# A change to a kernel

A Trainium2 kernel in raw Bass. Each change is traced through the code before it is run; then its result is given, and at the end why.

## The inputs

From the reference program:

~~~python
D_MODEL = 1024
BATCH = 1
SEQ = 512
DEPTH = 2
N_MEM = 256
HEAD_DIM = 64
N_MEM_HEADS = 4
MEM_WIDTH = N_MEM_HEADS * HEAD_DIM
CONV_WIDTH = D_MODEL - MEM_WIDTH
CONV_K = 3
N_Q_HEADS = CONV_WIDTH // HEAD_DIM
N_KV_HEADS = 4
GROUP = N_Q_HEADS // N_KV_HEADS
Q_WIDTH = N_Q_HEADS * HEAD_DIM
KV_WIDTH = N_KV_HEADS * HEAD_DIM
A_PROJ = 3 * CONV_WIDTH + MEM_WIDTH
B_PROJ = Q_WIDTH + MEM_WIDTH
WINDOW = 128
BLOCK = 128
REL_BUCKETS = 32
REL_MAX_DIST = 128
D_FF = ((8 * D_MODEL + 3 * 256 - 1) // (3 * 256)) * 256
N_A = DEPTH // 2
N_B = DEPTH - N_A
EPS = 1e-5
DEPTH_2 = 1
NSA_HEADS = 8
NSA_KV_GROUPS = 2
NSA_HEAD_DIM = 64
NSA_WIDTH = NSA_HEADS * NSA_HEAD_DIM
NSA_KV_WIDTH = NSA_KV_GROUPS * NSA_HEAD_DIM
CMP_LEN = 32
CMP_STRIDE = 16
CMP_HIDDEN = 256
SEL_BLOCK = 64
SEL_TOPN = 16
WINDOW_2 = 512
Q_BLOCK = 128
ROPE_THETA = 500000.0
ROPE_DIM = NSA_HEAD_DIM // 4
RET_HEADS = 4
RET_QK_DIM = 128
RET_V_DIM = 256
RET_QK_WIDTH = RET_HEADS * RET_QK_DIM
RET_CHUNK = 128
def setup_inputs(seed=0):
    out = dict(first_inputs(seed))
    for name, value in second_inputs(seed + 1).items():
        if name != "x":
            out[name + "_2"] = value
    return out
def setup_inputs(seed=0):
    import zlib
    import numpy as np
    out = dict(_drawn_inputs(seed))
    spreads = {}
    factors = {'kv_norm': 4.045,
     'b_sinks': 6.336,
     'mem_norm': 7.334,
     'b_nsa_gate_2': 8.0,
     'cmp_pe_k_2': 64.0,
     'cmp_pe_v_2': 8.0}
    for name, (base, spread) in spreads.items():
        noise = np.random.default_rng([zlib.crc32(name.encode()), seed]).standard_normal(out[name].shape)
        drawn = base * np.exp(spread * noise) if base else spread * noise
        out[name] = __import__('jax').numpy.asarray(drawn.astype(out[name].dtype))
    for name, factor in factors.items():
        out[name] = (out[name] * factor).astype(out[name].dtype)
    return out
~~~

## The kernel

This version passes the check below. Parts that the changes do not touch are left out, as marked.

~~~python
import math
import concourse.bass as bass
import numpy as np
from concourse import mybir
F32 = mybir.dt.float32
R32 = mybir.dt.float32r
BF16 = mybir.dt.bfloat16
ACT = mybir.ActivationFunctionType
ALU = mybir.AluOpType
AX = mybir.AxisListType
P = 128
S = 512
# ... lines 13 to 15 left out
HD = 64
# ... lines 17 to 20 left out
CT = 6
RAW = 4
SLOT = HALF * P
SCALE = HD ** -0.5
# ... lines 25 to 51 left out
N_RET = 195
N_ZN = 211
# ... lines 54 to 68 left out
GH = 4
# ... lines 70 to 76 left out
def build(nc, a, out):
    K1 = 1024
    ROW = 2 * K1
# ... lines 80 to 82 left out
    main = [(base + ROW - 1) // ROW * ROW]
    first_row = main[0]
    g0 = (limit - 2 * FT * ROW) // ROW * ROW
    rest = [g0 + 2 * FT * ROW]
    def at(name, shape, dtype, offset):
        return nc.alloc_sbuf_tensor_at(name, shape, dtype, offset=offset)
# ... lines 89 to 93 left out
    x = sb(main, "x", [P, KT, S])
    a_hi = sb(main, "a_hi", [P, KT, S], R32)
    a_lo = sb(main, "a_lo", [P, KT, S], R32)
    raw = sb(main, "raw", [P, RAW, SLOT])
    w_hi = sb(main, "w_hi", [P, 2, SLOT], R32)
    w_lo = sb(main, "w_lo", [P, 2, SLOT], R32)
    tmp_at = main[0]
    tmp = sb(main, "tmp", [P, 4, S])
    rstd = sb(main, "rstd", [P, S])
    diag_at = main[0]
    diag_hi = sb(main, "diag_hi", [P, TB, P], R32)
    acc_at = main[0]
    acc = sb(main, "acc", [P, S])
    mk1_at = main[0]
    mk1 = sb(main, "mk1", [P, 2, NMEM])
    mv1 = sb(main, "mv1", [P, 2, NMEM])
    acc2 = sb(main, "acc2", [P, S])
    ahead = sb(main, "ahead", [P, S], BF16)
    ones_r = sb(main, "ones_r", [P, P], R32)
    w2 = sb(main, "w2", [P, 2, 2, HD])
    ident = sb(main, "ident", [P, P])
    masks = sb(main, "masks", [P, P + TB * NCMP], BF16)
    vc = sb(main, "vc", [P, 2, HD])
    ones = sb(lead, "ones", [P, P])
# ... lines 118 to 125 left out
    rs_hi = sb(rest, "rs_hi", [P, TB], R32)
    rs_lo = sb(rest, "rs_lo", [P, TB], R32)
# ... lines 128 to 138 left out
    assert lead[0] <= first_row and main[0] <= g0 and rest[0] <= limit, (lead, main, g0, rest, limit)
    diag_lo = at("diag_lo", [P, TB, P], R32, acc_at)
    sq = at("sq", [P, 2, S], F32, tmp_at)
    sq2 = at("sq2", [P, 2, S], F32, tmp_at + 4096)
    g_hi = at("g_hi", [P, FT, S], R32, g0)
    g_lo = at("g_lo", [P, FT, S], R32, g0 + FT * 2 * K1)
    y_hi = at("y_hi", [P, KT, S], R32, g0)
    y_lo = at("y_lo", [P, KT, S], R32, g0 + 16 * K1)
    memx = at("memx", [P, KT, NMEM], F32, g0 + 32 * K1)
    mem_hi = at("mem_hi", [P, KT, NMEM], R32, g0 + 40 * K1)
    mem_lo = at("mem_lo", [P, KT, NMEM], R32, g0 + 48 * K1)
# ... lines 150 to 161 left out
    third_hi = at("third_hi", [P, KT * P], R32, g0 + 4 * K1)
    third_lo = at("third_lo", [P, KT * P], R32, g0 + 8 * K1)
    kv_hi = at("kv_hi", [P, KT, S], R32, g0)
    kv_lo = at("kv_lo", [P, KT, S], R32, g0 + 16 * K1)
# ... lines 166 to 173 left out
    pT_sw = [at("pT_sw0", [P, 2, GROUP * P], F32, g0 + 54 * K1), at("pT_sw1", [P, 2, GROUP * P], F32, diag_at)]
    bias = at("bias", [P, 12, 256], F32, g0 + 74 * K1)
    ym_hi = at("ym_hi", [P, 2, S], R32, tmp_at)
    ym_lo = at("ym_lo", [P, 2, S], R32, tmp_at + 4 * K1)
    t2 = at("t2", [P, 2, S], F32, mk1_at)
    pT_n = at("pT_n", [P, TB, GH * P], F32, tmp_at)
# ... lines 180 to 185 stand in the diff
    rot_r = at("rot_r", [P, 2, S], F32, g0 + 28 * K1)
    vs = at("vs", [P, TB, P], F32, g0 + 32 * K1)
    vw = at("vw", [P, TB, P], F32, g0 + 34 * K1)
    rope_r = at("rope_r", [P, 2, S], F32, g0 + 36 * K1)
    kcr = at("kcr", [P, S], F32, g0 + 40 * K1)
    vcr = at("vcr", [P, S], F32, g0 + 42 * K1)
    oa = at("oa", [P, GH, S], F32, g0 + 40 * K1)
# ... lines 193 to 195 left out
    p_c = at("p_c", [P, 2, GH * 2, 2, NCMP], F32, g0 + 48 * K1)
    pT_c = at("pT_c", [P, GH * P], F32, g0 + 52 * K1)
# ... lines 198 to 201 left out
    ya_hi = at("ya_hi", [P, GH, S], R32, g0)
    ya_lo = at("ya_lo", [P, GH, S], R32, g0 + 8 * K1)
# ... lines 204 to 214 left out
    yb_hi = at("yb_hi", [P, KT, S], R32, g0 + 56 * K1)
    yb_lo = at("yb_lo", [P, KT, S], R32, g0 + 72 * K1)
    mg_hi = at("mg_hi", [P, KT, S], R32, g0)
    mg_lo = at("mg_lo", [P, KT, S], R32, g0 + 32 * K1)
    last_hi = at("last_hi", [P, 2, KT * P], R32, g0 + 72 * K1)
    last_lo = at("last_lo", [P, 2, KT * P], R32, g0 + 80 * K1)
# ... lines 221 to 224 left out
    ps = nc.alloc_psum_tensor("ps", [P, 8, S], F32)
    def sem(name):
        return nc.alloc_semaphore(name)
# ... lines 228 to 334 left out
    cm_step = sem("cm_step")
    cm_exp = sem("cm_exp")
    cm_probs = sem("cm_probs")
    cm_turned = sem("cm_turned")
    cm_pT = sem("cm_pT")
    ns_scores = sem("ns_scores")
    ahead_in = sem("ahead_in")
    ns_max = sem("ns_max")
    ns_exp = sem("ns_exp")
    ns_den = sem("ns_den")
    ns_probs_d = sem("ns_probs_d")
    ns_probs_a = sem("ns_probs_a")
    ns_turned = sem("ns_turned")
    ns_pTd = sem("ns_pTd")
    ns_pTa = sem("ns_pTa")
    ns_pv = sem("ns_pv")
# ... lines 351 to 374 left out
        keys = 256 if b else P
# ... lines 376 to 380 left out
        bank, at = SW_PLACE[s][g]
# ... lines 382 to 386 left out
    SW_AT = {N_KV1 + u if u < TB else N_OUT1 + u - TB: u for u in range(NSW)}
    mem_out_bank = (2, 1)
    def late_width(n):
        return len(FIRST_TILES) * P if N_OUT1 <= n < N_OUT2 else len(LATE_TILES) * P if N_OUT2 <= n < N_FFN1 else KT * P
    NS = 16
    NS_FIRST, RT_FIRST = N_RET, N_ZN + 1
    RET_TURNS = {**{RT_FIRST + 2 + h: h for h in range(RH - 1)}, RT_FIRST + 6: RH - 1}
    def ns_unit(u):
        return u // 4, u % 4 // 2, u % 2, (u // 4 + 1) * P
    def short(n):
        return N_MA <= n < N_ZR and (n - N_MA) % 2 == 1
    def width(n):
        return GW * KT if n == N_GATE else GH * P if N_MA <= n < N_ZR and (n - N_MA) % 2 else KT * P
    ROPE = {N_SECOND: (0, kcr[:]), **{N_SECOND + 4 + t: (0, qn[:, t, :]) for t in range(GH)},
            N_SECOND + 8: (0, ks[:]), N_SECOND + 9: (0, kw[:])}
    for h in range(RH):
        ROPE[N_RET + 4 * h] = (1, qr[:, h, :])
        ROPE[N_RET + 4 * h + 1] = (1, kr[:, h, :])
# ... lines 405 to 451 left out
    with nc.Block() as block:
        @block.sync
        def _(sp):
            def load(n, slot, src, w):
                sp.wait_ge(w_lo_ready, n - (RAW - 1))
                sp.dma_start(raw[:, slot, 0:w], src).then_inc(raw_in[slot], 16)
# ... lines 458 to 475 left out
            for dst, src in ((w2, "cmp_w2"), (masks, "masks")):
                sp.dma_start(dst[:], a[src]).then_inc(small2_in, 16)
# ... lines 478 to 518 left out
            with sp.Fori(0, (N_ZR - N_MA) // RAW, 1) as i:
                for j in (0, 2):
                    load(i * RAW + (N_MA + j), (N_MA + j) % RAW, a["w8b"][i * 2 + (B_MA + j // 2)], KT * P)
                    load(i * RAW + (N_MA + j + 1), (N_MA + j + 1) % RAW, a["w_nsa_o"][i * 2 + j // 2], GH * P)
# ... lines 523 to 525 left out
            sp.wait_ge(zl_ready, GH + KT)
# ... lines 527 to 534 left out
        def _(pool):
# ... lines 536 to 593 left out
            for i, n in enumerate(m for t in range(N_SECOND, N_END) for m in handled(t) if m in ROPE):
# ... lines 595 to 625 left out
        def _(act):
            act.dma_start(x[:, 0, :], a["xT"][:, 0, :]).then_inc(x_in[0], 16)
            def split(n, w, slot=None, raw_slot=None, count=None):
                slot = n % 2 if slot is None else slot
                raw_slot = n % RAW if raw_slot is None else raw_slot
                act.wait_ge(raw_in[raw_slot], 16 * (n // RAW + 1) if count is None else count)
                if not isinstance(n, int) or n >= 2:
                    act.wait_ge(blk_done, n - 1)
                act.activation(w_hi[:, slot, 0:w], raw[:, raw_slot, 0:w], ACT.Copy)\
                    .then_inc(w_hi_ready, 1)
            def square(v, k, slot, src, cols=S, first=False):
# ... lines 637 to 641 left out
                act.activation(sq[:, slot, 0:cols], src, ACT.Square).then_inc(sq_ready, 1)
            def operand(k, g):
                act.activation(a_hi[:, k, :], x[:, k, :], ACT.Copy, scale=gains[:, g, bass.ds(k, 1)])\
                    .then_inc(a_hi_ready, 1)
            def spread(v, dst, cols=S):
                act.wait_ge(norm_spread, spreads(v) + 1)
                act.activation(dst, ps[:, stat_bank, 0:cols], ACT.Copy).then_inc(rstd_ready, 1)
# ... lines 649 to 671 left out
            def mem_evac(layer, t, r):
# ... lines 673 to 676 left out
                act.activation(pT[:, r, 1, :], ps[:, 7, :], ACT.Copy).then_inc(mem_pT1, 1)
            def mem_out(layer, t):
                act.wait_ge(mem_pv, 2 * layer + t + 1)
                dst = ym_hi[:, t, :] if layer else y_hi[:, CT + t, :]
                act.activation(dst, ps[:, mem_out_bank[layer], :], ACT.Copy).then_inc(ym_hi_ready, 1)
            act.wait_ge(ones_ready, 1)
            act.activation(half[:], ones[:, 0:TB], ACT.Copy, scale=-0.5).then_inc(half_ready, 1)
            mid = KT * P // 2
            def first_half(n):
                act.wait_ge(first_in[n], 16)
                act.activation(w_hi[:, n, 0:mid], raw[:, n, 0:mid], ACT.Copy).then_inc(first_hi, 1)
            def second_half(n):
                act.wait_ge(raw_in[n], 16)
                act.activation(w_hi[:, n, mid:KT * P], raw[:, n, mid:KT * P], ACT.Copy).then_inc(w_hi_ready, 1)
# ... lines 691 to 701 left out
            act.activation(third_hi[:], raw[:, 2, 0:KT * P], ACT.Copy).then_inc(w_hi_ready, 1)
# ... lines 703 to 712 left out
            def conv_out(i):
                act.wait_ge(conv_step, 5 * i + 5)
                act.activation(y_hi[:, i, :], y_s[:], ACT.Copy).then_inc(yc_hi_ready, 1)
            for n in range(N_QM0, N_OUT0 + 1):
# ... lines 717 to 727 left out
                if n in (1, 2):
                    act.wait_ge(mem_in, 16)
                    for k in range((n - 1) * KT // 2, n * KT // 2):
                        act.activation(mem_hi[:, k, :], memx[:, k, :], ACT.Copy,
                                       scale=gains[:, G_MEM, k:k + 1]).then_inc(mem_hi_ready, 1)
                if n == 4:
                    act.wait_ge(table_mm, 1)
                    act.activation(table[:], ps[0:12, 6, 0:NREL], ACT.Copy, scale=-1.0).then_inc(table_ready, 1)
                    act.wait_ge(small_in, 16 * 4)
                    act.activation(sinks[:], sinks[:], ACT.Copy, scale=-1.0).then_inc(sinks_ready, 1)
# ... lines 738 to 748 left out
            def out_phase(n0, v, g):
                for n in range(n0 + 1, n0 + KT + 1):
                    if n + 1 == N_FFN1:
                        act.wait_ge(raw_in[N_FFN1 % RAW], 16 * (N_FFN1 // RAW + 1))
                        act.wait_ge(blk_done, N_FFN1 - 1)
                        act.activation(w_hi[:, N_FFN1 % 2, 0:mid], raw[:, N_FFN1 % RAW, 0:mid], ACT.Copy)\
                            .then_inc(first_hi, 1)
                        act.activation(w_hi[:, N_FFN1 % 2, mid:KT * P], raw[:, N_FFN1 % RAW, mid:KT * P], ACT.Copy)\
# ... lines 757 to 760 left out
            def ffn(layer, n0, v, q0, r0):
                def body(i, first=False, last=False):
                    for j in range(2):
# ... lines 764 to 767 left out
                        count = (i + (r0 + 1 + j)) * 16
                        m = i * 2 + j
                        if first and j == 0:
                            split(n + 2, w, 0, 2, count)
                            spread(v, rstd[:])
                            split(n + 3, w, 1, 3, count)
                        act.wait_ge(lin_read, q + 1)
                        act.activation(tmp[:, 2 * j, :], tmp[:, 2 * j, :], ACT.Silu).then_inc(silu_ready, 1)
                        if not (first and j == 0):
                            split(n + 2, w, 0, (2 * j + 2) % 4, count)
                        act.wait_ge(gu_ready, p + 1)
                        act.activation(g_hi[:, m, :], tmp[:, 2 * j + 1, :], ACT.Copy).then_inc(g_hi_ready, 1)
                        if not (first and j == 0):
                            split(n + 3, w, 1, (2 * j + 3) % 4, count)
# ... lines 782 to 785 left out
            def down(n0, q0, v, g, r0):
                def body(i, first=False, last=False):
                    for j in range(2):
                        n = i * 4 + (n0 + 2 * j)
                        w = KT * P if last and j else SLOT
                        count = (i + (r0 + 1 + (1 if j else 0))) * 16
                        split(n + 2, w, 0, (2 * j + 2) % 4, count)
                        residual(i * 2 + j, i * 2 + (q0 + j), v, g, j, first=first)
                        split(n + 3, w, 1, (2 * j + 3) % 4, count)
# ... lines 795 to 802 left out
            for k in range(KT):
                act.activation(kv_hi[:, k, :], x[:, k, :], ACT.Copy, scale=gains[:, G_KV, k:k + 1])\
# ... lines 805 to 813 left out
            def sw_evac(u, s):
# ... lines 815 to 818 left out
                act.activation(pT_sw[s][:, 0:tiles, :], ps[:, 6:6 + tiles, 0:GROUP * P], ACT.Copy)\
                    .then_inc(sw_pT, 1)
            def sw_out(u):
                hp, b, _, _ = sw_unit(u)
                act.wait_ge(sw_pv, u + 1)
                act.activation(y_hi[:, GROUP * hp:GROUP * hp + GROUP, b * P:(b + 1) * P],
                               ps[:, 1, 0:GROUP * P].rearrange("p (g t) -> p g t", g=GROUP),
                               ACT.Copy).then_inc(ys_hi_ready, 1)
# ... lines 827 to 854 left out
            act.dma_start(rope_r[:], a["rope"][1]).then_inc(rope_in, 16)
            def ns_exps(u):
                keys = ns_unit(u)[3]
                for j in range(GH):
                    act.wait_ge(ns_max, GH * u + j + 1)
                    act.activation(p_n[:, u % 2, j, 0:keys], p_n[:, u % 2, j, 0:keys], ACT.Exp,
                                   bias=nmx[:, u % 2, j:j + 1], scale=-1.0, accum_out=den[:, u % 2, j:j + 1])\
                        .then_inc(ns_exp, 1)
            def ns_normalise(u):
                keys = ns_unit(u)[3]
                act.wait_ge(ns_den, 2 * u + 2)
                act.wait_ge(ns_exp, GH * u + GH)
                for j in (2, 3):
                    act.activation(p_n[:, u % 2, j, 0:keys], p_n[:, u % 2, j, 0:keys], ACT.Copy,
                                   scale=den[:, u % 2, j:j + 1]).then_inc(ns_probs_a, 1)
            def ns_evac(u, js):
                b, jp, br, keys = ns_unit(u)
                if u:
                    act.wait_ge(ns_pv, u)
                for j in js:
                    act.wait_ge(ns_turned, GH * u + j + 1)
                    act.activation(pT_n[:, 0:b + 1, j * P:(j + 1) * P],
                                   ps[:, 6 + j % 2, 0:keys].rearrange("p (c t) -> p c t", t=P), ACT.Copy)\
                        .then_inc(ns_pTa, 1)
            def ns_out(u):
                b, jp, br, keys = ns_unit(u)
                if jp and br:
                    act.wait_ge(ns_pv, u + 1)
                    act.activation(oa[:, :, b * P:(b + 1) * P],
                                   ps[:, 1, :].rearrange("p (j t) -> p j t", j=GH), ACT.Copy)\
                        .then_inc(oa_ready, 1)
            def ret_keys(h):
# ... lines 887 to 890 left out
                act.activation(k_tok[:], ps[:, 3, 0:(TB - 1) * P].rearrange("p (j d) -> p j d", d=P), ACT.Copy,
                               scale=k_decay[:, h:h + 1]).then_inc(rt_kt, 1)
            def ret_evac(h):
                act.wait_ge(rt_turned, 2 * h + 2)
                act.activation(ob[h // 2][:, h % 2 * 2 + 1, :], ps[:, 7, :], ACT.Copy).then_inc(rt_ob1, 1)
            def gate_split():
# ... lines 897 to 899 left out
                act.activation(by_tile[:, :, 0, :],
                               raw[:, N_GATE % RAW, 0:GW * KT].rearrange("p (k c) -> p k c", k=KT), ACT.Copy)\
                    .then_inc(w_hi_ready, 1)
            def last_split(n):
                act.wait_ge(raw_in[n % RAW], 16 * (n // RAW + 1))
                act.wait_ge(blk_done, N_FIN)
                act.activation(last_hi[:, n % 2], raw[:, n % RAW, 0:KT * P], ACT.Copy).then_inc(w_hi_ready, 1)
# ... lines 907 to 910 left out
            def rounded(i, src, dst):
                act.wait_ge(prod_ready, i + 1)
                act.activation(dst, src, ACT.Copy).then_inc(zh_ready, 1)
# ... lines 914 to 932 left out
            for n in range(N_SECOND, N_END):
                if NS_FIRST < n <= NS_FIRST + NS:
                    ns_evac(n - 1 - NS_FIRST, (1,))
                if NS_FIRST + 2 <= n <= NS_FIRST + NS:
                    ns_out(n - 2 - NS_FIRST)
# ... lines 938 to 948 left out
                if NS_FIRST < n <= NS_FIRST + NS:
                    ns_evac(n - 1 - NS_FIRST, (2, 3))
                if n == NS_FIRST + NS:
                    ns_out(NS - 1)
                if n == N_SECOND + 3:
                    spread(V_LAST, rstd[:])
                if n in (N_SECOND + 4, N_SECOND + 5):
                    for m in on_tensor(n):
                        act.wait_ge(turn_mm, turned_before(m)[1] + 1)
                        act.activation(TURN[m], ps[:, turn_bank(m), :].rearrange("p (b f) -> p b f", b=TB),
                                       ACT.Copy).then_inc(turn_ready, 1)
                if n == N_SECOND + 8:
                    act.wait_ge(cmp_hidden, 1)
                    for i in range(2):
                        rows = slice(HD * i, HD * i + 2 * NCMP)
# ... lines 964 to 968 left out
                        .then_inc(gate_ready, 1)
                if NS_FIRST <= n < NS_FIRST + NS:
                    ns_exps(n - NS_FIRST)
                if n == NS_FIRST:
                    ns_normalise(0)
                    act.wait_ge(cm_step, 5)
                    act.activation(p_c[:], p_c[:], ACT.Exp).then_inc(cm_exp, 1)
                if NS_FIRST < n < NS_FIRST + NS:
                    ns_normalise(n - NS_FIRST)
                if n == RT_FIRST - 1:
                    act.wait_ge(ns_turned, GH * NS)
                    act.dma_start(decay[:], a["decay"]).then_inc(decay_in, 16)
                if n in RET_TURNS:
                    ret_evac(RET_TURNS[n])
                if RT_FIRST <= n < RT_FIRST + RH:
                    ret_keys(n - RT_FIRST)
            act.wait_ge(zl_ready, GH + 2 * KT)
# ... lines 986 to 991 left out
        def _(dve):
            def split(n, w, slot=None, raw_slot=None):
# ... lines 994 to 996 left out
                dve.tensor_tensor(w_lo[:, slot, 0:w], raw[:, raw_slot, 0:w],
                                  w_hi[:, slot, 0:w].bitcast(F32), ALU.subtract).then_inc(w_lo_ready, 1)
            def operand(k, g, count):
                dve.wait_ge(a_hi_ready, count)
                dve.scalar_tensor_tensor(a_lo[:, k, :], x[:, k, :], gains[:, g, bass.ds(k, 1)],
                                         a_hi[:, k, :].bitcast(F32), ALU.mult, ALU.subtract)\
# ... lines 1003 to 1007 left out
            def diagonal(v, tiles=TB, rs=rs):
# ... lines 1009 to 1013 left out
                dve.tensor_tensor(rs_lo[:, 0:tiles], rs[:, 0:tiles], rs_hi[:, 0:tiles].bitcast(F32), ALU.subtract)\
# ... lines 1015 to 1050 left out
            def mem_out(layer, t):
                dve.wait_ge(ym_hi_ready, 2 * layer + t + 1)
                hi, lo = (ym_hi[:, t, :], ym_lo[:, t, :]) if layer else (y_hi[:, CT + t, :], y_lo[:, CT + t, :])
                dve.tensor_tensor(lo, ps[:, mem_out_bank[layer], :], hi.bitcast(F32), ALU.subtract)\
                    .then_inc(ym_lo_ready, 1)
            mid = KT * P // 2
            def first_half(n):
                dve.wait_ge(first_hi, n + 1)
                dve.tensor_tensor(w_lo[:, n, 0:mid], raw[:, n, 0:mid], w_hi[:, n, 0:mid].bitcast(F32),
                                  ALU.subtract).then_inc(first_lo, 1)
            def second_half(n):
                dve.wait_ge(w_hi_ready, n + 1)
                dve.tensor_tensor(w_lo[:, n, mid:KT * P], raw[:, n, mid:KT * P],
                                  w_hi[:, n, mid:KT * P].bitcast(F32), ALU.subtract).then_inc(w_lo_ready, 1)
# ... lines 1065 to 1068 left out
            def mem_low(k):
                dve.wait_ge(mem_hi_ready, k + 1)
                dve.scalar_tensor_tensor(mem_lo[:, k, :], memx[:, k, :], gains[:, G_MEM, k:k + 1],
                                         mem_hi[:, k, :].bitcast(F32), ALU.mult, ALU.subtract)\
# ... lines 1073 to 1082 left out
            dve.tensor_tensor(third_lo[:], raw[:, 2, 0:KT * P], third_hi[:].bitcast(F32), ALU.subtract)                .then_inc(w_lo_ready, 1)
# ... lines 1084 to 1088 left out
            def conv_low(i):
                dve.wait_ge(yc_hi_ready, i + 1)
                dve.tensor_tensor(y_lo[:, i, :], y_s[:], y_hi[:, i, :].bitcast(F32), ALU.subtract)\
# ... lines 1092 to 1126 left out
            def mem_keys():
                dve.wait_ge(norm_pow, V_MEM + 1)
                dve.wait_ge(blk_done, N_MEMKV + 4)
                for c, bank in enumerate(MEM_BANKS[0]):
                    for half in range(2):
                        cols = slice(half * NMEM, (half + 1) * NMEM)
                        dve.tensor_scalar(mem_k[:, c, cols], ps[:, bank, cols], rs[:, c:c + 1], None, ALU.mult)\
                            .then_inc(lin_read, 1)
            def mem_values():
                dve.wait_ge(blk_done, N_CONV)
                for c, bank in enumerate(MEM_BANKS[1]):
                    for half, mv in enumerate((mv0, mv1)):
# ... lines 1139 to 1193 left out
            def out_phase(n0, g, count):
                for m in range(KT):
                    residual(m, n0 + m, out_bank(n0 + m))
                    operand(m, g, count + m + 1)
                    split(n0 + m + 2, late_width(n0 + m + 2))
            def ffn(layer, n0, v, q0):
                def body(i, first=False, last=False):
                    for j in range(2):
# ... lines 1202 to 1221 left out
                        dve.tensor_tensor(g_lo[:, m, :], tmp[:, 2 * j + 1, :],
                                          g_hi[:, m, :].bitcast(F32), ALU.subtract)\
# ... lines 1224 to 1231 left out
            def down(n0, g, count):
                def body(i, last=False):
                    for j in range(2):
# ... lines 1235 to 1239 left out
                        operand(m, g, i * 2 + (count + j + 1))
# ... lines 1241 to 1250 left out
            for k in range(KT):
                dve.wait_ge(kv_hi_ready, k + 1)
                dve.scalar_tensor_tensor(kv_lo[:, k, :], x[:, k, :], gains[:, G_KV, k:k + 1],
                                         kv_hi[:, k, :].bitcast(F32), ALU.mult, ALU.subtract)\
# ... lines 1255 to 1282 left out
            def sw_out(u):
                hp, b, _, _ = sw_unit(u)
                dve.wait_ge(ys_hi_ready, u + 1)
                dve.tensor_tensor(y_lo[:, GROUP * hp:GROUP * hp + GROUP, b * P:(b + 1) * P],
                                  ps[:, 1, 0:GROUP * P].rearrange("p (g t) -> p g t", g=GROUP),
                                  y_hi[:, GROUP * hp:GROUP * hp + GROUP, b * P:(b + 1) * P].bitcast(F32),
                                  ALU.subtract).then_inc(ys_lo_ready, 1)
# ... lines 1290 to 1340 left out
            for m in range(KT):
# ... lines 1342 to 1346 left out
                if m == KT - 2:
                    slot, src = N_FFN1 % 2, N_FFN1 % RAW
                    dve.wait_ge(first_hi, 3)
                    dve.tensor_tensor(w_lo[:, slot, 0:mid], raw[:, src, 0:mid], w_hi[:, slot, 0:mid].bitcast(F32),
                                      ALU.subtract).then_inc(first_lo, 1)
                    dve.wait_ge(w_hi_ready, N_FFN1 + 1)
                    dve.tensor_tensor(w_lo[:, slot, mid:KT * P], raw[:, src, mid:KT * P],
                                      w_hi[:, slot, mid:KT * P].bitcast(F32), ALU.subtract).then_inc(w_lo_ready, 1)
# ... lines 1355 to 1360 left out
            def rotate(n):
                kind, i = ROPE[n][0], turned_before(n)[0]
                dve.wait_ge(rope_in, 16 * 2)
                if kind:
# ... lines 1365 to 1367 left out
                    src, sin, dst = strip_of(n), rope_r[:, 1, :], rot_r[:, i % 2, :]
                    dve.tensor_tensor(dst[0:HD], src[HD:P], sin[HD:P], ALU.mult)
                    dve.tensor_tensor(dst[HD:P], src[0:HD], sin[0:HD], ALU.mult).then_inc(rope_sin, 1)
# ... lines 1371 to 1378 left out
            def gate_split():
                by_tile = w_hi[:, N_GATE % 2, 0:2 * GW * KT].rearrange("p (k h c) -> p k h c", k=KT, h=2)
                dve.wait_ge(w_hi_ready, N_GATE + 1)
                dve.tensor_tensor(by_tile[:, :, 1, :],
                                  raw[:, N_GATE % RAW, 0:GW * KT].rearrange("p (k c) -> p k c", k=KT),
                                  by_tile[:, :, 0, :].bitcast(F32), ALU.subtract).then_inc(w_lo_ready, 1)
# ... lines 1385 to 1388 left out
            def windows_of(i, g, odd):
# ... lines 1390 to 1394 left out
                of, to = slice(HD * g, HD * g + HD), slice(HD * odd, HD * odd + HD)
                half = CSTRIDE // 2
                rows = (kcr, vcr)[i][of]
                src = bass.AP(tensor=rows.tensor, offset=rows.offset + odd,
                              ap=[rows.ap[0], [CSTRIDE, 2], [2, half], [CSTRIDE, NCMP]])
                place = pe2[of, i, odd].rearrange("p (w l) -> p w l", w=2).unsqueeze(3)\
                    .to_broadcast([HD, 2, half, NCMP])
                dve.tensor_tensor(windows[i][to].rearrange("p (w l) c -> p w l c", w=2)
                                  [:, :, :, g * NCMP:(g + 1) * NCMP], src, place, ALU.add)\
                    .then_inc(windows_ready, 1)
            def cmp_maxima():
                nm = nm32[:].rearrange("p (h k) -> p h k", h=2)
                for h, bank in enumerate((1, 7)):
# ... lines 1408 to 1413 left out
                for h, bank in enumerate((1, 7)):
# ... lines 1415 to 1418 left out
            def cmp_weights():
# ... lines 1420 to 1428 left out
                w = d32[:].rearrange("p (b j g) -> p b j g", b=TB, j=GH)
                gates = gate_n[:].rearrange("p b (g j r) -> p b j g r", g=2, j=GH)[:, :, :, :, 0]
# ... lines 1431 to 1436 left out
            def ns_maxima(u):
                keys = ns_unit(u)[3]
# ... lines 1439 to 1441 left out
                if u >= 2:
                    dve.wait_ge(ns_turned, GH * (u - 1))
                for j in range(GH):
# ... lines 1445 to 1447 left out
            def ns_normalise(u):
                b, jp, br, keys = ns_unit(u)
                dve.wait_ge(ns_exp, GH * u + GH)
                dve.reciprocal(den[:, u % 2, :], den[:, u % 2, :]).then_inc(ns_den, 1)
                dve.wait_ge(ns_den, 2 * u + 1)
                dve.wait_ge(gate_ready, 1)
                gates = gate_n[:, b, :].rearrange("p (g j r) -> p g j r", g=2, j=GH)
                by_group = den[:, u % 2, :].rearrange("p (g j) -> p g j", g=2)
                dve.tensor_tensor(by_group, by_group, gates[:, :, 2 * jp:2 * jp + 2, 1 + br], ALU.mult)\
                    .then_inc(ns_den, 1)
                dve.wait_ge(ns_den, 2 * u + 2)
                dve.tensor_tensor(p_n[:, u % 2, 0:2, 0:keys], p_n[:, u % 2, 0:2, 0:keys],
                                  den[:, u % 2, 0:2].unsqueeze(2).to_broadcast([P, 2, keys]), ALU.mult)\
                    .then_inc(ns_probs_d, 1)
            def ns_evac(u):
                b, jp, br, keys = ns_unit(u)
                if u:
                    dve.wait_ge(ns_pv, u)
                dve.wait_ge(ns_turned, GH * u + 1)
                dve.tensor_copy(pT_n[:, 0:b + 1, 0:P], ps[:, 6, 0:keys].rearrange("p (c t) -> p c t", t=P))\
                    .then_inc(ns_pTd, 1)
            def cmp_evac(u):
                if ns_unit(u)[2]:
# ... lines 1471 to 1503 left out
            def ret_norm(h):
# ... lines 1505 to 1507 left out
                for ic in range(TB):
                    dve.tensor_scalar(on[:, ic, :], ret_bank(ic), bn2[:, h % 2, ic, 0:1],
                                      bn2[:, h % 2, ic, 1:2], ALU.subtract, ALU.mult).then_inc(rt_norm, 1)
# ... lines 1511 to 1513 left out
            def left_over(i, src, hi, lo):
                dve.wait_ge(zh_ready, i + 1)
                dve.tensor_tensor(lo, src, hi.bitcast(F32), ALU.subtract).then_inc(zl_ready, 1)
            def epilogue(n):
# ... lines 1518 to 1537 left out
                elif n < N_MA or N_ZR <= n < N_MB:
                    i = n - N_ZN if n < N_MA else n - N_ZR
                    scaled(n, bank, t)
                    if n < N_MA:
                        dve.wait_ge(oa_ready, TB)
                        o, hi, lo, k = oa[:, i, :], ya_hi, ya_lo, i
                    else:
                        dve.wait_ge(rt_ob1, RH)
                        o, hi, lo, k = ob[i // 4][:, i % 4, :], yb_hi, yb_lo, 4 + i
                    dve.wait_ge(gated, e + 1)
                    dve.tensor_tensor(t, t, o, ALU.mult).then_inc(prod_ready, 1)
                    left_over(k, t, hi[:, i, :], lo[:, i, :])
# ... lines 1550 to 1568 left out
            for n in range(N_SECOND, N_END):
                if n == N_SECOND + 3:
                    dve.wait_ge(rstd_ready, spreads(V_LAST) + 1)
                    epilogue(N_SECOND)
                    epilogue(N_SECOND + 1)
                if n == NS_FIRST + 1:
                    ns_evac(0)
                if n >= N_SECOND + 3:
                    epilogue(n - 1)
                if NS_FIRST + 1 < n <= NS_FIRST + NS:
                    ns_evac(n - 1 - NS_FIRST)
                if n == N_MA + 1:
                    split(n + 1, width(n + 1))
                if RT_FIRST + 1 <= n < RT_FIRST + 1 + RH:
                    ret_statistics(n - RT_FIRST - 1)
                if NS_FIRST < n < NS_FIRST + NS:
                    ns_maxima(n - NS_FIRST)
                if n == NS_FIRST + 1:
                    cmp_weights()
# ... lines 1588 to 1591 left out
                if N_END - 3 <= n < N_END - 1:
                    m = n + 1
                    dve.wait_ge(w_hi_ready, m + 1)
                    dve.tensor_tensor(last_lo[:, m % 2], raw[:, m % RAW, 0:KT * P],
                                      last_hi[:, m % 2].bitcast(F32), ALU.subtract).then_inc(w_lo_ready, 1)
                if n == NS_FIRST:
# ... lines 1598 to 1602 left out
                if NS_FIRST < n <= NS_FIRST + NS:
                    cmp_evac(n - 1 - NS_FIRST)
# ... lines 1605 to 1626 left out
                for m in handled(n) if n != NS_FIRST else ():
# ... lines 1628 to 1641 left out
                if n == N_GATE:
                    dve.wait_ge(cmp_mm, 1)
                    dve.wait_ge(cmp_clear, 1)
                    for g in range(2):
                        rows = slice(HD * g, HD * g + HD)
# ... lines 1647 to 1651 left out
                if n == NS_FIRST + 1:
                    cmp_normalise()
                if NS_FIRST < n < NS_FIRST + NS:
                    ns_normalise(n - NS_FIRST)
# ... lines 1656 to 1685 left out
        def _(pe):
            def strip(n, hi, lo, bank, kt=KT, k0=0, cols=S, slot=None, start=True, stop=True,
# ... lines 1688 to 1695 left out
                for at, k in enumerate(order):
# ... lines 1697 to 1704 left out
                    a_h, a_l = tiles[k] if tiles else (hi[:, k0 + k, 0:cols], lo[:, k0 + k, 0:cols])
# ... lines 1706 to 1739 left out
            def spread(v, tiles=TB):
                pe.wait_ge(ones_r_ready, 1)
                for part, diag in enumerate((diag_hi, diag_lo)):
# ... lines 1743 to 1747 left out
            def mem_scores_of(layer, t):
# ... lines 1749 to 1758 left out
                for b in range(TB):
                    for r in range(2):
                        rows = slice(HD * r, HD * r + HD)
# ... lines 1762 to 1774 left out
            def mem_values(layer, t):
# ... lines 1776 to 1781 left out
                for c in range(2):
                    for r in range(2):
                        ins = pe.matmul(ps[HD * r:HD * r + HD, mem_out_bank[layer], :],
                                        mv[:, c, t * P + HD * r:t * P + HD * r + HD], pT[:, r, c, :],
# ... lines 1786 to 1802 left out
            def mem_rows(n):
                i = n - N_MEMKV
                pe.wait_ge(w_lo_ready, n + 1)
                for j in range(2):
# ... lines 1807 to 1810 left out
                    for c, bank in enumerate(MEM_BANKS[i // 4]):
# ... lines 1812 to 1868 left out
            def ffn(n0, v, q0, count):
                def body(i, first=False):
                    for j in range(4):
# ... lines 1872 to 1878 left out
                        strip(n, a_hi, a_lo, j, slot=j % 2,
                              ready=(a_lo_ready, count) if first and j == 0 else None,
# ... lines 1881 to 1898 left out
            def sw_scores_of(u):
# ... lines 1900 to 1905 left out
                for s, g in SW_ORDER:
                    rows = slice(HD * s, HD * s + HD)
# ... lines 1908 to 1929 left out
            def sw_values(u):
# ... lines 1931 to 1937 left out
                for c in range(keys // P):
                    for s in range(2):
                        h = 2 * hp + s
                        ins = pe.matmul(ps[HD * s:HD * s + HD, 1, 0:GROUP * P],
                                        vn[:, k0 // P + c, h * HD:(h + 1) * HD], pT_sw[s][:, c, :],
# ... lines 1943 to 2018 left out
            def hidden():
# ... lines 2020 to 2022 left out
                for l in range(CLEN // 2):
                    for i in range(2):
                        ins = pe.matmul(ps[HD * i:HD * i + 2 * NCMP, 4, 0:256], windows[i][:, l, :], w1[:, i, l, :],
# ... lines 2026 to 2036 left out
            def compressed():
                pe.wait_ge(cmp_hid, 1)
                for i in range(2):
                    for g in range(2):
                        for m in range(2):
                            inner = hid[:, i, m, g * NCMP:(g + 1) * NCMP]
                            if i == 0:
                                o = ps[HD * g:HD * g + HD, 4, 256:256 + NCMP]
                                ins = pe.matmul(o, w2[:, 0, m, :], inner, start=(m == 0), stop=(m == 1))
                            else:
                                o = ps[0:NCMP, 7, 256 + g * HD:256 + (g + 1) * HD]
                                ins = pe.matmul(o, inner, w2[:, 1, m, :], start=(m == 0), stop=(m == 1))
                ins.then_inc(cmp_mm, 1)
            def cmp_scores(h):
# ... lines 2051 to 2059 left out
                for k in range(2 * GH):
                    b, j = 2 * h + k // GH, k % GH
                    ins = pe.matmul(ps[:, bank, 2 * k * NCMP:2 * (k + 1) * NCMP],
                                    qn[:, j, b * P:(b + 1) * P], kc[:],
                                    start=False, stop=(k == 2 * GH - 1))
                ins.then_inc(cm_scores, 1)
            def ns_scores_of(u):
                b, jp, br, keys = ns_unit(u)
                if u:
                    pe.wait_ge(ns_max, GH * u)
# ... lines 2070 to 2077 stand in the diff
                pe.wait_ge(*((ns_probs_d, u + 1) if js[0] == 0 else (ns_probs_a, 2 * u + 2)))
                for j in js:
                    if j >= 2:
                        pe.wait_ge(*((ns_pTd, u + 1) if j == 2 else (ns_pTa, 3 * u + 1)))
                    for c in range(b + 1):
                        ins = pe.transpose(ps[:, 6 + j % 2, c * P:(c + 1) * P],
                                           p_n[:, u % 2, j, c * P:(c + 1) * P], ident[:])
                    ins.then_inc(ns_turned, 1)
            def cmp_turn(u):
                b, jp, br, keys = ns_unit(u)
                pe.wait_ge(ns_pTa, 3 * u + 2)
                pe.wait_ge(cm_probs, 5)
                for k in range(GH):
                    head = p_c[:, b // 2, b % 2 * GH + 2 * jp + k % 2, k // 2, :]
                    ins = pe.transpose(ps[0:NCMP, 6, k * P:(k + 1) * P], head, ident[:])
                ins.then_inc(cm_turned, 1)
            def ns_values(u):
                b, jp, br, keys = ns_unit(u)
                pe.wait_ge(ns_pTd, u + 1)
                pe.wait_ge(ns_pTa, 3 * u + 3)
                if jp == 0 and br == 0:
                    pe.wait_ge(oa_ready, b) if b else pe.wait_ge(cm_step, 5)
                heads = slice(2 * jp * P, 2 * (jp + 1) * P)
                for c in range(b + 1):
                    for g in range(2):
                        ins = pe.matmul(ps[HD * g:HD * g + HD, 1, heads], (vs, vw)[br][:, c, g * HD:(g + 1) * HD],
                                        pT_n[:, c, 2 * g * P:2 * (g + 1) * P],
                                        start=(br == 0 and c == 0), stop=False)
                if br:
                    pe.wait_ge(cm_pT, u // 2 + 1)
                    for g in range(2):
                        ins = pe.matmul(ps[HD * g:HD * g + HD, 1, heads], vc[:, g, :],
                                        pT_c[:, 2 * g * P:2 * (g + 1) * P], start=False, stop=True)
                ins.then_inc(ns_pv, 1)
            def ret_scores(h):
                if h:
                    pe.wait_ge(rt_att, h)
                for j in range(TB):
                    block = slice(j * P, (j + 1) * P)
# ... lines 2117 to 2120 left out
                for j in range(TB - 1):
                    block = slice(j * P, (j + 1) * P)
                    ins = pe.transpose(ps[:, 3, block], kr[:, h, block], ident[:])
                ins.then_inc(rt_scores, 1)
            def ret_products(h):
                pe.wait_ge(rt_kt, h + 1)
                for j, kv in enumerate((ps[:, 4, 0:RDV], ps[:, 4, RDV:2 * RDV], ps[:, 3, 0:RDV])):
# ... lines 2128 to 2186 left out
            def final_rows(i):
                pe.wait_ge(w_lo_ready, N_FIN + i + 1)
                pe.wait_ge(zl_ready, GH + KT + i + 1)
# ... lines 2190 to 2195 left out
            def final_blocks():
                pe.wait_ge(zl_ready, GH + 2 * KT)
# ... lines 2198 to 2230 left out
            def beside_ns(n, k):
                u = n - 1 - NS_FIRST
                if k == 0 and u == NS - 1:
                    ns_turn(u, (2, 3))
                if k == int(u == NS - 1) and ns_unit(u)[2]:
                    cmp_turn(u)
                if n == NS_FIRST + NS and k == 3:
                    ns_values(NS - 1)
# ... lines 2239 to 2241 left out
            for n in range(N_SECOND, N_END):
# ... lines 2243 to 2265 left out
                if NS_FIRST + 2 <= n <= NS_FIRST + NS:
                    ns_values(n - 2 - NS_FIRST)
                if NS_FIRST < n <= NS_FIRST + NS:
                    u = n - 1 - NS_FIRST
# ... lines 2270 to 2275 left out
                    else:
                        if ns_unit(u - 1)[2]:
# ... lines 2278 to 2281 left out
                        if u < NS - 1:
                            ns_scores_of(u + 1)
                    if u < NS - 1:
                        ns_turn(u, (2, 3))
                if not NS_FIRST < n <= NS_FIRST + NS:
# ... lines 2287 to 2291 left out
                if n == RT_FIRST:
                    pe.wait_ge(ns_max, GH * NS)
# ... lines 2294 to 2306 left out
                if n == N_MA + 1:
                    pe.wait_ge(zl_ready, GH)
                if n == N_MA + 2:
                    pe.wait_ge(rt_att, RH)
                if n == N_MB + 1:
                    pe.wait_ge(zl_ready, GH + KT)
# ... lines 2313 to 2332 left out
def relative_onehot():
    exact, count, far = 16, 32, 128
# ... lines 2335 to 2449 left out
~~~

## The check

Each version is built for the chip and then run in the instruction-level simulator with its race detector on. The run must end, and the outputs must be finite and agree with the reference within bounds. A version can fail by a data race, a semaphore race, a deadlock, NaN or inf, wrong values, a read of memory that it has not written, or a refusal by the build. The simulator fills memory that was never written with NaN and refuses most reads of bytes that still belong to an earlier tile.

## Change 1, to the kernel above

~~~diff
--- before.py
+++ after.py
@@ -180,6 +180,9 @@
     qn = at("qn", [P, GH, S], F32, g0)
     ks = at("ks", [P, S], F32, g0 + 8 * K1)
     kw = at("kw", [P, S], F32, g0 + 10 * K1)
+    qnr = at("qnr", [P, GH, S], R32, g0)
+    ksr = at("ksr", [P, S], R32, g0 + 8 * K1)
+    kwr = at("kwr", [P, S], R32, g0 + 10 * K1)
     windows = [at(f"windows{i}", [P, CLEN // 2, 2 * NCMP], F32, g0 + (12 + 8 * i) * K1) for i in range(2)]
     p_n = at("p_n", [P, 2, GH, S], F32, g0 + 12 * K1)
     rope_n = at("rope_n", [P, 2, S], F32, g0 + 28 * K1)
@@ -2070,8 +2073,8 @@
                 for j in range(2):
                     for g in range(2):
                         r = slice(HD * g, HD * g + HD)
-                        ins = pe.matmul(ps[:, 2 + 2 * g + j, 0:keys], qn[r, 2 * jp + j, b * P:(b + 1) * P],
-                                        (ks, kw)[br][r, 0:keys], start=True, stop=True)
+                        ins = pe.matmul(ps[:, 2 + 2 * g + j, 0:keys], qnr[r, 2 * jp + j, b * P:(b + 1) * P],
+                                        (ksr, kwr)[br][r, 0:keys], start=True, stop=True)
                 ins.then_inc(ns_scores, 1)
             def ns_turn(u, js):
                 b, jp, br, keys = ns_unit(u)
~~~

### Trace

1. The diff, hunk by hunk.
 - Hunk 1 adds three names at existing addresses: `qnr` [128, 4, 512] R32 at g0, `ksr` [128, 512] at g0+8K, `kwr` at g0+10K. They alias `qn`, `ks` and `kw`.
 - Hunk 2 changes the operands in `ns_scores_of`: stationary `qn` becomes `qnr`, moving `(ks, kw)[br]` becomes `(ksr, kwr)[br]`. Output banks 2..5, flags and `ns_scores` are untouched.

2. Addresses and space. `qn` takes 4·512·4 = 8192 bytes, so g0..g0+8K; `ks` takes 2048 bytes to g0+10K; `kw` ends at g0+12K, where `windows`/`p_n` begin. The new names have the same shapes and 4-byte elements, so their ranges coincide exactly. `at()` places at a given offset and does not advance `main`, `lead` or `rest`, so the space assertion is unchanged.

3. Indices by hand, from `ns_unit(u)` = (u//4, u%4//2, u%2, (u//4+1)·128).
 - u=0: b=0, jp=0, br=0, keys=128. j=0,1 and g=0,1 write banks 2, 3, 4, 5 from `qnr[0:64 or 64:128, 0..1, 0:128]` and `ksr[r, 0:128]`.
 - u=7: b=1, jp=1, br=1, keys=256: heads 2 and 3, columns 128:256, `kwr[r, 0:256]`.
 - u=15: b=3, keys=512: columns 384:512 and a full bank of 512 fp32.
 - All are in bounds. Contraction rows start at partition 0 or 64 on both operands, and the output covers 128 partitions.

4. Operand legality. Both operands become R32 together, so the types are not mixed. The kernel already gives R32 tiles such as `a_hi` and `a_lo` to `strip`, although its matmul lines are left out. The output remains fp32 PSUM, N ≤ 512. Is an R32 operand refused when its bytes were produced as F32? The Trainium skill does not say, and no printed line states such a rule, so a refusal remains a risk and not a finding.

5. Are the bytes written and ordered before the first read? `ROPE` names `qn[:, t, :]`, `ks[:]` and `kw[:]` as destinations. Those writers use the F32 names on the same physical bytes. The waits ahead of the matmuls are partly left out, but the hunk changes neither them nor the issue position. The same byte ranges are read by the same PE instructions, and `if u: pe.wait_ge(ns_max, GH * u)` is retained. With u=1 it needs 4, with u=15 it needs 60: the previous unit's four maxima. No new overlap arises.

6. Semaphores. The last of four matmuls still carries `.then_inc(ns_scores, 1)`, totalling 16 over the sixteen units. `act.wait_ge(ns_max, GH * u + j + 1)` and the turns retain their counts. Neither a deadlock nor a semaphore race is introduced.

7. What does R32 do to the numbers? The kernel's own split shows it. `act.activation(w_hi[...], raw[...], ACT.Copy)` writes R32, then `raw - w_hi.bitcast(F32)` goes into `w_lo`. Were R32 an exact carrier of fp32, every such difference would be zero and the paired operands pointless. The same pairing appears for `a_hi/a_lo`, `g_hi/g_lo`, `y_hi/y_lo` and `kv_hi/kv_lo`. R32 therefore drops low mantissa bits, and the kernel carries the remainder for these operands.

8. Does the new product carry the remainder? No. There is a single `pe.matmul` per (j, g), with `start=True, stop=True`; no `qn_lo` or `ks_lo` exists. The old call consumed `qn` and `ks` in F32. The new one consumes both at reduced precision, and the lost part is never added back.

9. Where the loss goes. The scores feed `ns_maxima` and then `ACT.Exp` with `scale=-1.0` in `ns_exps`. An absolute score error becomes a relative error in each probability. Normalisation by `den` removes only what all keys share. `ns_normalise` multiplies by gates, whose bias `b_nsa_gate_2` is enlarged eightfold. `ns_values` accumulates both branches into bank 1, `oa` takes the result, and `epilogue` multiplies it into `t` for the output projection. All sixteen units are affected, so this is not an edge effect. `cmp_scores` still reads `qn[:, j, ...]` in F32, so only the selected and window branches are reduced.

10. Is NaN possible? Truncated finite inputs yield finite scores, and the maximum subtracted comes from those same scores. The exponent argument does not grow. That suspicion closes on `bias=nmx[...]`.

11. Weighing. Addresses, bounds, order and counts close. The one substantive alteration is an uncompensated R32 product where F32 stood, in a kernel that pays for hi/lo pairs in its projections. The exact bound is not printed, so a pass stays possible; a builder refusal of F32-produced bytes is the other open risk. The forecast is finite values outside the bound.

Verdict before the run: it gives wrong values (chance of passing: 29 in 100).

### Result

The version read memory that it had not written, or went out of bounds.

~~~text
RuntimeError: Attempt to read data for sbuf tensor qnr_134 (id: 91) accessed memory that's potentially conflicting with
  - qn_131 (line 88, 
~~~

## Trying a fix

The message names a read of the SBUF tensor `qnr_134`, id 91, as conflicting with `qn_131`, whose entry gives line 88; the rest is cut. Change 1 makes `qnr` with a second `at()` call at g0, over the 8192 bytes of `qn`. `ROPE` names `qn[:, t, :]` as the destination, so the bytes belong to `qn`. The stationary operand in `ns_scores_of` then reads them as `qnr`, which no printed line writes. Equal addresses do not give one tensor the other's written bytes. The changed `pe.matmul` operands set the fault off; the moving operands `ksr` and `kwr` have the same slip over `ks` and `kw`. A repair must read the owning tensors while keeping the R32 type. `bitcast(R32)` at the matmul does this for all three, and leaves the F32 reader `cmp_scores` alone; retyping the writers would touch left-out lines.

~~~diff
--- before.py
+++ after.py
@@ -181,7 +181,4 @@
     ks = at("ks", [P, S], F32, g0 + 8 * K1)
     kw = at("kw", [P, S], F32, g0 + 10 * K1)
-    qnr = at("qnr", [P, GH, S], R32, g0)
-    ksr = at("ksr", [P, S], R32, g0 + 8 * K1)
-    kwr = at("kwr", [P, S], R32, g0 + 10 * K1)
     windows = [at(f"windows{i}", [P, CLEN // 2, 2 * NCMP], F32, g0 + (12 + 8 * i) * K1) for i in range(2)]
     p_n = at("p_n", [P, 2, GH, S], F32, g0 + 12 * K1)
@@ -2074,6 +2071,7 @@
                     for g in range(2):
                         r = slice(HD * g, HD * g + HD)
-                        ins = pe.matmul(ps[:, 2 + 2 * g + j, 0:keys], qnr[r, 2 * jp + j, b * P:(b + 1) * P],
-                                        (ksr, kwr)[br][r, 0:keys], start=True, stop=True)
+                        ins = pe.matmul(ps[:, 2 + 2 * g + j, 0:keys],
+                                        qn[r, 2 * jp + j, b * P:(b + 1) * P].bitcast(R32),
+                                        (ks, kw)[br][r, 0:keys].bitcast(R32), start=True, stop=True)
                 ins.then_inc(ns_scores, 1)
             def ns_turn(u, js):
~~~

Both operands now name the tensors that hold the written bytes, so the conflict over `qnr`, `ksr` and `kwr` should go. Shapes, addresses, waits and the 16 increments of `ns_scores` stay as they were. Two risks remain: the build may refuse R32 operands whose producers wrote F32, and the uncompensated R32 scores may leave the bounds. Neither bound nor rule is printed, so a pass is somewhat more likely than not. Chance of passing: 57 in 100.

The patched version was refused by the build.

~~~text
DOES NOT COMPILE: [INTERNAL_ERROR] [NCC_INLA001] Unhandled exception with message: === BIR verification failed ===
Reason: Instruction output is consumed by FP32r matmult I-8179 but is not rounded to FP32r
Instruction: I-891
Opcode: TensorTensor
Instruction Source: (TensorTensor: I-891)Source Kernel "kernel:"File "kernel.py",line 598
Output index: 0
Argument AP:
Access Pattern: [[512,128],[1,512]]
Offset: 0
Memory Location: {ks_132}@SB<0,145408>(128x2048)#Internal DebugInfo: <ks_132||[128, 512]>
[cut]
~~~

### A second try, on top of the first

The first try's patch fell short: the conflict on `qnr_134` is gone, and a build rule now shows. The message says that the output of instruction I-891, a `TensorTensor` at line 598, feeds FP32r matmult I-8179 but is not rounded to FP32r. The location is `ks_132`, 128 partitions of 2048 bytes, written whole; the trace below it is cut. Line 598 lies in the left-out body of the pool loop over `ROPE`, so it likely takes its output from that table, where `ks[:]` is F32. The bitcast in `ns_scores_of` retypes the read and rounds nothing. `qn` and `kw` stand in the same table and need the same cure. A repair can make the producer write R32; the `ROPE` destinations are the printed place. `kcr`, `qr` and `kr` stay F32.

~~~diff
--- before.py
+++ after.py
@@ -398,6 +398,6 @@
     def width(n):
         return GW * KT if n == N_GATE else GH * P if N_MA <= n < N_ZR and (n - N_MA) % 2 else KT * P
-    ROPE = {N_SECOND: (0, kcr[:]), **{N_SECOND + 4 + t: (0, qn[:, t, :]) for t in range(GH)},
-            N_SECOND + 8: (0, ks[:]), N_SECOND + 9: (0, kw[:])}
+    ROPE = {N_SECOND: (0, kcr[:]), **{N_SECOND + 4 + t: (0, qn[:, t, :].bitcast(R32)) for t in range(GH)},
+            N_SECOND + 8: (0, ks[:].bitcast(R32)), N_SECOND + 9: (0, kw[:].bitcast(R32))}
     for h in range(RH):
         ROPE[N_RET + 4 * h] = (1, qr[:, h, :])
~~~

If line 598 writes the table's destination, its output becomes R32 for all six strips and the build should accept the matmuls; tensors, waits and counts do not move. The left-out uses are the risk: another writer may name `ks` directly, or a step may read the destination back as R32. `cmp_scores` now also reads rounded `qn`, and the uncompensated scores may miss the bounds. These risks together leave the outcome near even. Chance of passing: 50 in 100.

The patched version passed the check.

The run confirms that six `ROPE` destinations typed R32 satisfy the build, and that the single R32 product stays within the bounds; the patched version was not run on a chip. That left-out line 598 writes through this table was a guess, which the pass supports. The first try's "retyping the writers would touch left-out lines" is false: the writers were retyped in the printed `ROPE`. The patch cures the fault; it gives up unrounded `qn` in `cmp_scores`. No run tested the `qn` and `kw` entries alone.

## Why change 1 failed

Two rules decide the case. The simulator "refuses most reads of bytes that still belong to an earlier tile"; as the first run shows, that covers a second name over live bytes. Before the change these lines were protected by reading `qn`, `ks` and `kw` under the names that `ROPE` fills.

The second rule comes from the build's message after the first try: the output of a `TensorTensor` that an FP32r matmul consumes must be rounded to FP32r by that instruction. The F32 operands before the change were outside that rule. An R32 view at the reader satisfies the first rule only; the writer's output type satisfies the second.

A chip has only addresses here, and the waits ahead of these matmuls are unchanged, so the refusal over names likely concerns the checker alone.

The trace in hindsight. Step 5 went wrong. It saw that "Those writers use the F32 names on the same physical bytes" and closed the question by address and order, assuming that a write through `qn` counts for a read through `qnr`. The check's sentence on bytes of an earlier tile should have kept it open.

Step 4 asked the right second question, whether R32 operands produced as F32 are refused, and left it as a risk. The build confirmed it once the names were mended.

Step 11 ranked precision loss first, although a refused read comes before any comparison of outputs. Steps 7 to 9 built that suspicion; the patched version keeps the single uncompensated R32 product and passes, so the loss was within the bounds for these inputs. The counts in steps 2, 3 and 6 hold.

To carry over. When a change reads live bytes through another tensor, of whatever dtype, look for a write through that tensor before the first read; a view of the tensor that was written is accepted. For R32 matmul operands check also that the producing instruction itself writes R32, which a view at the reader does not supply.
